# Modulated transformer block with two feed-forward layers and bidirectional gated-scan mixer

A Trainium2 kernel in raw Bass, and a series of changes to it. Each change is traced through the code, then its result is given.

The kernel normalizes and modulates 768 tokens, runs a feed-forward layer in two token groups, then a mixer over GLA pairs and HGRN heads in both directions, then a second feed-forward layer on the latent tokens. Weights are streamed through two slots per pair, and the scalar and vector engines split each into a high and a low part so that `product` issues three matmuls per term. The modulation vectors come in 36 blocks: the tensor engine's `ada` multiplies a block into `ada_row_ps`, the vector engine's `ada_take` copies it to `ada_row`, `ada_turn` turns it into `ada_ps`, and `ada_out` adds a bias and stores it in `mods`. The first eight blocks run in an opening loop; the others are placed by `ada_plan` inside the feed-forward phases. All order between engines is by semaphore counts, some of them raised by `SEED` at the start.

## The inputs

The reference program's inputs, by name, type and shape:

~~~text
x: float32 [1, 512, 1024]
c: float32 [1, 1024]
ctx: float32 [1, 256, 1024]
c_ctx: float32 [1024]
w_ada: float32 [1, 1024, 9216]
b_ada: float32 [1, 9216]
ln_gain: float32 [1, 3, 1024]
ln_bias: float32 [1, 3, 1024]
ffn1_w_in: float32 [1, 1024, 5632]
ffn1_w_out: float32 [1, 2816, 1024]
w_mix_in: float32 [1, 1024, 4128]
gla_a2_fwd: float32 [1, 16, 256]
gla_a2_bwd: float32 [1, 16, 256]
gla_a_bias_fwd: float32 [1, 256]
gla_a_bias_bwd: float32 [1, 256]
hgrn_lb_logits: float32 [2, 2, 512]
gla_norm_gain: float32 [1, 128]
hgrn_norm_gain: float32 [1, 128]
w_mix_out: float32 [1, 1024, 1024]
ffn2_w_in: float32 [1, 1024, 5632]
ffn2_w_out: float32 [1, 2816, 1024]
~~~

## The kernel

This version passes the check below. Parts that the changes do not touch are left out, as marked.

~~~python
from contextlib import ExitStack
import concourse.bass as bass
from concourse import mybir
F32 = mybir.dt.float32
F32R = mybir.dt.float32r
I32 = mybir.dt.int32
ALU = mybir.AluOpType
ACT = mybir.ActivationFunctionType
P = 128
D = 1024
KT = D // P
FF = 2816
CTX, SEQ = 256, 512
TOK = CTX + SEQ
TC, TL = CTX // P, SEQ // P
TT = TC + TL
CHUNK = 32
NCH = TOK // CHUNK
CPT = P // CHUNK
CC = CTX // CHUNK
LC = SEQ // CHUNK
ALPHA = 2.0 ** 0.25
GLA_PAIRS, HGRN_HEADS = 2, 4
C_GQ, C_GK, C_GV, C_GG, C_LR = 0, 256, 512, 1024, 1536
C_RQ, C_RFF, C_RFB, C_RI, C_RG = 1568, 2080, 2592, 3104, 3616
R_BADA, R_GBIAS, R_LB, R_GAIN, R_C = 0, 72, 76, 92, 94
N_ROWS = 110
SLOT = 8 * 256
# ... lines 29 to 31 left out
ADA_FIRST = 8
ADA_BLOCKS = 36
SEED = 1
class Steps:
    def __init__(self, sem, names_gla, names_hgrn):
        self.sem, self.names = sem, {"G": list(names_gla), "H": list(names_hgrn)}
        self.turn = 0
    def at(self, group, name):
        kind, n = group
        base = 0 if kind == "G" else GLA_PAIRS * len(self.names["G"])
        return base + n * len(self.names[kind]) + (self.names[kind].index(name) + 1)
    def before(self, group):
        kind, n = group
        base = 0 if kind == "G" else GLA_PAIRS * len(self.names["G"])
        return base + n * len(self.names[kind])
    def start(self, group):
        self.kind, self.turn = group[0], 0
    def done(self, ins, name):
        assert self.names[self.kind][self.turn] == name, (self.names[self.kind][self.turn], name)
        self.turn += 1
        ins.then_inc(self.sem, 1)
    def end(self):
        assert self.turn == len(self.names[self.kind])
def heads_of(kind):
    return ((0, 0, 64), (1, 64, 64)) if kind == "G" else ((0, 0, 128),)
def scan_tiles(d):
    return list(range(TT)) if d == 0 else list(range(TC))[::-1] + list(range(TC, TT))[::-1]
# ... lines 59 to 105 left out
def build(nc, t, out):
    with ExitStack() as ctx:
        def sb(name, shape, dt=F32, where=ctx):
            return where.enter_context(nc.sbuf_tensor(name, shape, dt))
        def sem(name):
            return ctx.enter_context(nc.semaphore(name))
# ... lines 112 to 119 left out
        hfull = work[:, 3 * D:4 * D].rearrange("p (k c) -> p k c", c=P)
        ident = sb("ident", [P, P])
        ones = sb("ones", [P, P])
        rows = sb("rows", [P, P])
# ... lines 124 to 140 left out
        def ffn_set(where, tag, n_hidden, n):
            return (sb(f"hid_hi_{tag}", [P, n_hidden, n], F32R, where),
                    sb(f"hid_lo_{tag}", [P, n_hidden, n], F32R, where),
                    sb(f"yT_{tag}", [P, KT, n], F32, where),
                    sb(f"glu_{tag}", [P, 4, n], F32, where))
        n1, n2 = FFN1_GROUPS[0][1] * P, SEQ
        with ExitStack() as s1:
            ffn1 = ffn_set(s1, "ffn1", max(FFN1_PARTS), n1)
            ada_slots = [sb("ada_block", [P, KT, 256], F32, s1)]
            ada_row = sb("ada_row", [2, 256], F32, s1)
        with ExitStack() as s0:
            ada_slots += [sb(f"ada_block{i}", [P, KT, 256], F32, s0) for i in range(1, 4)]
# ... lines 153 to 166 left out
        T = [work[:, i * TOK:(i + 1) * TOK] for i in range(5)]
# ... lines 168 to 174 left out
        psA = ctx.enter_context(nc.psum_tensor("psA", [P, 4, 512], F32))
        psX = ctx.enter_context(nc.psum_tensor("psX", [P, 4, 512], F32))
        turn = psX[:, 0:2, :].rearrange("p a b -> p (a b)")
        turn_y = psX[:, 2:4, :].rearrange("p a b -> p (a b)")
        ada_row_ps = psX[0:2, 3, 0:256]
        ada_ps = psX[:, 2, 0:4].rearrange("p (a b) -> p a b", b=2)
        def ada_slot(b):
            return ada_slots[0 if b is None else b % 4]
        def xn_of(q):
            glu = ffn1[3] if q < 2 * TT else ffn2[3]
            return xn if q % 2 == 0 else glu[:, :, :].rearrange("p a b -> p (a b)")[:, 0:D]
# ... lines 186 to 214 left out
        s_xnew = sem("x_updated")
        s_silu = sem("silu_ready")
        s_hf = sem("hidden_ready")
        s_hidhi = sem("hidden_hi_ready")
# ... lines 219 to 249 left out
        last_pair = pair - 1
        ada_plan, ada_after, block_at = {}, [], ADA_FIRST
        for name in "AB":
            for n, _, p_in, p_out, _, _ in ffn_phases[name]:
                for start, count in ((p_in, n // 2), (p_out, 4)):
                    if block_at + count > ADA_BLOCKS:
                        continue
                    extra = (ADA_BLOCKS - ADA_FIRST) - 25 > len(ada_plan)
                    ada_plan[start] = (block_at - start, block_at + count if extra else None)
                    block_at += count + extra
# ... lines 260 to 287 left out
        def slot_view(buf, k, c):
            return buf[:, 0:k * c].rearrange("p (k c) -> p k c", c=c)
        def halves(k):
            return (0, (k + 1) // 2), ((k + 1) // 2, k)
        def mix_group_pair(g):
            return mix_pair + 2 * g[1] + (2 * GLA_PAIRS if g[0] == "H" else 0)
        block = ctx.enter_context(nc.Block())
        @block.sync
        def _(sp):
            def slot_free(s, p):
                sp.wait_ge(s_lo[s], p + SEED)
            def ffn_loads(phases, wi, wo):
                for n, first, p_in, p_out, _, _ in phases:
# ... lines 301 to 315 left out
            def gain_bias(s):
                for dst, name in ((gain_b, "ln_gain"), (bias_b, "ln_bias")):
                    sp.dma_start(dst, t[name][s:s + 1, :].broadcast_to([P, D])).then_inc(s_gb, 16)
# ... lines 319 to 325 left out
            sp.dma_start(rows[R_C + 8:R_C + 16, :], t["c_ctx"]).then_inc(s_const, 16)
            sp.dma_start(ident[:, :], t["k_ident"]).then_inc(s_const, 16)
            sp.dma_start(ones[:, :], t["k_ones"]).then_inc(s_const, 16)
            sp.dma_start(cmask[:, :], t["k_cmask"]).then_inc(s_const, 16)
# ... lines 330 to 342 left out
            def mix_slot(s, p, *pieces):
                slot_free(s, p)
                if len(pieces) == 2:
                    for i, c0 in enumerate(pieces):
                        sp.dma_start(slot_view(w_raw[s], 2 * KT, P)[:, i * KT:(i + 1) * KT, :],
                                     wmi[:, :, bass.ds(c0, P)]).then_inc(s_loaded[s], 16)
                    return
                (c0, width), = pieces
                for a, b in halves(KT):
                    sp.dma_start(slot_view(w_raw[s], KT, width)[:, a:b, :],
                                 wmi[:, a:b, bass.ds(c0, width)]).then_inc(s_loaded[s], 16)
# ... lines 354 to 386 left out
        def _(pool):
# ... lines 388 to 390 left out
            def ada(b):
                if not isinstance(b, int):
                    pool.wait_ge(s_ada_done, b)
                elif b >= 4:
                    pool.wait_ge(s_ada_done, b if b >= ADA_FIRST else b - 3)
                first = isinstance(b, int) and b < ADA_FIRST
                pool.dma_start(ada_slot(b if first else None)[:, :, :], wad[:, :, bass.ds(b * 256, 256)]
                               ).then_inc(s_ada_first[b % 4] if first else s_ada_loaded, 16)
            for b in range(ADA_FIRST):
                ada(b)
            for name in "AB":
# ... lines 402 to 415 left out
        def _(act):
            def split_hi(s, p):
                act.wait_ge(s_loaded[s], p * 32 + 32)
                act.wait_ge(s_lo[s], p + SEED)
                act.wait_ge(s_done[s], p)
                nc.scalar.activation(w_hi[s][:, :], w_raw[s][:, :], ACT.Copy).then_inc(s_hi[s], 1)
            n_stat = [0]
            def std_of():
                n_stat[0] += 1
                act.wait_ge(s_stat, n_stat[0])
                nc.scalar.activation(std[:, :], mv[:, 1:2], ACT.Sqrt, bias=eps_ln[:, :]).then_inc(s_std, 1)
# ... lines 427 to 440 left out
            def norms(posts, pres):
                for i in range(max(len(posts), len(pres))):
                    if posts:
                        std_of()
                    if posts and pres and i:
                        modulate(pres[i - 1])
                    if pres:
                        std_of()
                    if not posts and i:
                        modulate(pres[i - 1])
                if pres:
                    modulate(pres[-1])
            def ffn(phases, bufs, n, gate_count, gated, segs):
                hid_hi, _, yT, glu = bufs
                sg, hf = glu[:, 0:2, :], glu[:, 2:4, :]
                for j, (tiles, _, p_in, p_out, i0, _) in enumerate(phases):
                    with act.Fori(0, tiles // 2) as i:
                        p = i + p_in
                        act.wait_ge(s_done[0], p + 1)
                        split_hi(0, p + 1)
                        act.wait_ge(s_hf, i * 2 + 2 * i0 + SEED)
                        for u in range(2):
                            nc.scalar.activation(sg[:, u, :], psA[:, u, 0:n], ACT.Silu).then_inc(s_silu, 1)
                        act.wait_ge(s_done[1], p + 1)
                        split_hi(1, p + 1)
                        for u in range(2):
                            act.wait_ge(s_hf, i * 2 + (2 * i0 + u + 1) + SEED)
                            nc.scalar.activation(hid_hi[:, bass.ds(i * 2 + u, 1), :], hf[:, u:u + 1, :],
                                                 ACT.Copy).then_inc(s_hidhi, 1)
                    def out_pair(p, u, d):
                        act.wait_ge(s_done[0], p + 1)
                        split_hi(0, p + 1)
                        act.wait_ge(s_done[1], p + 1)
                        if j == 0:
                            for v in range(2):
                                nc.scalar.activation(yT[:, bass.ds(d + v, 1), :], psA[:, 2 * u + v:2 * u + v + 1, 0:n],
                                                     ACT.Copy).then_inc(s_y0, 1)
# ... lines 478 to 488 left out
                act.wait_ge(s_scale, gate_count)
                act.wait_ge(s_y1, y1_after[phases[0][2]] + SEED)
                for k in range(KT):
                    for v, a, b in segs:
                        ins = nc.scalar.activation(yT[:, k, a:b], yT[:, k, a:b], ACT.Copy,
                                                   scale=gate_w[:, k, v:v + 1])
                ins.then_inc(s_ygate, 1)
            for ring in (s_silu, s_y0):
                act.sem_inc(ring, SEED)
            act.wait_ge(s_cols, 1)
            nc.scalar.activation(small[:, 0:16], cols[:, R_C:R_C + 16], ACT.Silu).then_inc(s_silu_c, 1)
# ... lines 500 to 514 left out
                def wait_self(name):
                    act.wait_ge(acs.sem, acs.at(g, name))
                def wait_dve(name):
                    act.wait_ge(dvs.sem, dvs.at(g, name))
                def wait_pe(name):
                    act.wait_ge(pes.sem, pes.at(g, name))
                def gating(d, s):
                    lat = slice(TC * P, TOK)
                    edge = CHUNK - 1 if d == 0 else 0
                    wait_dve(f"b{d}")
                    acs.done(nc.scalar.activation(qdec[d][:, :], T[4][:, lat], ACT.Exp, scale=s), f"eb{d}")
                    acs.done(nc.scalar.activation(T[0][:, lat], T[4][:, lat], ACT.Exp, scale=-s), f"einv{d}")
                    acs.done(nc.scalar.activation(
                        dec[d][:, :], T[4].rearrange("p (n c) -> p n c", c=CHUNK)[:, :, edge], ACT.Exp, scale=s),
                        f"dec{d}")
                    wait_dve(f"diff{d}")
                    acs.done(nc.scalar.activation(T[3], T[3], ACT.Exp, scale=s), f"tail{d}")
# ... lines 532 to 633 left out
        def _(dve):
            own = [0]
            def link(ins):
                own[0] += 1
                ins.then_inc(s_own, 1)
                dve.wait_ge(s_own, own[0])
            def split_lo(s, p):
                dve.wait_ge(s_hi[s], p + 1)
                nc.vector.tensor_tensor(w_lo[s][:, :], w_raw[s][:, :], w_hi[s][:, :].bitcast(F32),
                                        ALU.subtract).then_inc(s_lo[s], 1)
            def ada_take(b):
                dve.wait_ge(s_ada_done, b + 1)
                nc.vector.tensor_copy(ada_row[:, :], ada_row_ps).then_inc(s_ada_row, 1)
            def ada_out(b):
                dve.wait_ge(s_ada_turned, b + 1)
                bias = cols[:, bass.ds(b * 2, 2)].unsqueeze(2).to_broadcast([P, 2, 2])
                nc.vector.tensor_tensor(mods[:, bass.ds(b * 2, 2), :], ada_ps, bias, ALU.add).then_inc(s_ada_out, 1)
            n_stat = [0]
            def normalize(src, dst, done):
                for i in range(2):
                    ins = nc.vector.bn_stats(stats[:, 6 * i:6 * i + 6], src[:, i * 512:(i + 1) * 512])
                link(ins)
                n_stat[0] += 1
                nc.vector.bn_aggr(mv[:, :], stats[:, :]).then_inc(s_stat, 1)
                dve.wait_ge(s_stat, n_stat[0])
                dve.wait_ge(s_std, n_stat[0])
                link(nc.vector.reciprocal(rstd[:, :], std[:, :]))
                done(nc.vector.tensor_scalar(dst, src, mv[:, 0:1], rstd[:, 0:1], ALU.subtract, ALU.mult))
            def pre(q):
                tt, s = pre_jobs[q]
                if q > 1:
                    dve.wait_ge(s_turned, q - 1)
                normalize(xtok[:, tt, :], xn_of(q), lambda ins: ins.then_inc(s_xn, 1))
            def low_part(q):
                tt, s = pre_jobs[q]
                dve.wait_ge(s_hhi, q + 1)
                nc.vector.tensor_tensor(h_lo[:, :, tt * P:(tt + 1) * P], hfull,
                                        h_hi[:, :, tt * P:(tt + 1) * P].bitcast(F32), ALU.subtract).then_inc(s_h, 1)
# ... lines 672 to 683 left out
            def norms(posts, pres):
                for i in range(max(len(posts), len(pres))):
                    if posts:
                        post(posts[i])
                    if posts and pres and i:
                        low_part(pres[i - 1])
                    if pres:
                        pre(pres[i])
                    if not posts and i:
                        low_part(pres[i - 1])
                if pres:
                    low_part(pres[-1])
            def scale_of(s):
                dve.wait_ge(s_ada_out, min(12 * s + 8, ADA_BLOCKS))
                dve.wait_ge(s_mod, (0, TT, 2 * TT)[s])
                nc.vector.tensor_scalar(scale1[:, :, :], mods[:, 24 * s:24 * s + 8, :], 1.0, None,
                                        ALU.add).then_inc(s_scale, 1)
            def gate_of(s):
                dve.wait_ge(s_ada_out, 12 * s + 12)
                nc.vector.tensor_scalar(gate_w[:, :, :], mods[:, 24 * s + 16:24 * s + 24, :],
                                        1.0 if s == 1 else 0.5, None, ALU.mult).then_inc(s_scale, 1)
            def ffn(phases, bufs, n):
                hid_hi, hid_lo, yT, glu = bufs
                sg, hf = glu[:, 0:2, :], glu[:, 2:4, :]
                for j, (tiles, _, p_in, p_out, i0, _) in enumerate(phases):
                    with dve.Fori(0, tiles // 2) as i:
                        p = i + p_in
                        split_lo(0, p + 1)
                        if p_in in ada_plan:
                            ada_take(p + ada_plan[p_in][0])
                        dve.wait_ge(s_done[1], p + 1)
                        dve.wait_ge(s_hid, i * 2 + 2 * i0 + SEED)
                        for u in range(2):
                            dve.wait_ge(s_silu, i * 2 + (2 * i0 + u + 1) + SEED)
                            nc.vector.tensor_tensor(hf[:, u, :], psA[:, 2 + u, 0:n], sg[:, u, :],
                                                    ALU.mult).then_inc(s_hf, 1)
                        split_lo(1, p + 1)
                        for u in range(2):
                            dve.wait_ge(s_hidhi, i * 2 + (2 * i0 + u + 1))
                            nc.vector.tensor_tensor(hid_lo[:, bass.ds(i * 2 + u, 1), :], hf[:, u:u + 1, :],
                                                    hid_hi[:, bass.ds(i * 2 + u, 1), :].bitcast(F32),
                                                    ALU.subtract).then_inc(s_hid, 1)
                        if p_in in ada_plan:
                            ada_out(p + ada_plan[p_in][0])
                    if p_in in ada_plan and ada_plan[p_in][1] is not None:
                        ada_take(ada_plan[p_in][1])
                        ada_out(ada_plan[p_in][1])
                    def out_pair(p, u, d):
                        split_lo(0, p + 1)
                        if p_out in ada_plan:
                            ada_take(p + ada_plan[p_out][0])
                        dve.wait_ge(s_done[1], p + 1)
                        if j:
                            for v in range(2):
                                y = yT[:, bass.ds(d + v, 1), :]
                                nc.vector.tensor_tensor(y, psA[:, 2 * u + v:2 * u + v + 1, 0:n], y,
                                                        ALU.add).then_inc(s_y1, 1)
                    if j:
                        dve.wait_ge(s_y0, y0_after[p_out] + SEED)
                        dve.wait_ge(s_y1, y1_before[p_out] + SEED)
                    if p_out + 3 == last_pair:
                        for o in range(3):
                            out_pair(p_out + o, o % 2, 2 * o)
                            split_lo(1, p_out + o + 1)
                        dve.wait_ge(s_done[1], p_out + 4)
                        for v in range(2):
                            y = yT[:, 6 + v:7 + v, :]
                            nc.vector.tensor_tensor(y, psA[:, 2 + v:3 + v, 0:n], y, ALU.add).then_inc(s_y1, 1)
                    else:
                        with dve.Fori(0, 2) as hh:
                            for u in range(2):
                                p = hh * 2 + (p_out + u)
                                out_pair(p, u, hh * 4 + 2 * u)
                                split_lo(1, p + 1)
                                if p_out in ada_plan:
                                    ada_out(p + ada_plan[p_out][0])
                    if p_out in ada_plan and ada_plan[p_out][1] is not None:
                        ada_take(ada_plan[p_out][1])
                        ada_out(ada_plan[p_out][1])
            for ring in (s_lo[0], s_lo[1], s_hf, s_hid, s_y1):
                dve.sem_inc(ring, SEED)
            dve.wait_ge(s_cols_ps, 1)
            nc.vector.tensor_copy(cols[:, :], psX[:, 3, 0:N_ROWS]).then_inc(s_cols, 1)
            dve.wait_ge(s_cols, 1)
            lg = cols[:, R_LB:R_LB + 16].rearrange("p (d l h) -> p d l h", d=2, l=2)
            ex = small[:, 16:32].rearrange("p (d l h) -> p d l h", d=2, l=2)
            link(nc.vector.tensor_tensor(lb[:, :, :], lg[:, :, 0, :], lg[:, :, 1, :], ALU.max))
            for l in range(2):
                ins = nc.vector.tensor_tensor(ex[:, :, l, :], lg[:, :, l, :], lb[:, :, :], ALU.subtract)
            link(ins)
            dve.wait_ge(s_lbe, 1)
            link(nc.vector.tensor_tensor(lb1[:, :, :], ex[:, :, 0, :], ex[:, :, 1, :], ALU.add))
            link(nc.vector.reciprocal(lb1[:, :, :], lb1[:, :, :]))
            link(nc.vector.tensor_tensor(lb[:, :, :], ex[:, :, 0, :], lb1[:, :, :], ALU.mult))
            link(nc.vector.tensor_scalar(lb1[:, :, :], lb[:, :, :], -1.0, 1.0, ALU.mult, ALU.add))
            dve.wait_ge(s_x, 16 * (TT + 2 * TL + 1))
            for i in range(TL):
                x = xtok[:, TC + i, :]
                nc.vector.tensor_tensor(x[:, 0:512], x[:, 0:512], prow[i], ALU.add)
                ins = nc.vector.tensor_tensor(x[:, 512:D], x[:, 512:D], pcol, ALU.add)
            link(ins)
            for b in range(ADA_FIRST):
                ada_take(b)
                ada_out(b)
            scale_of(0)
            for s in range(2):
                split_lo(s, 0)
            norms([], range(TT))
            for g, (t0, nt) in enumerate(FFN1_GROUPS):
                ffn(ffn_phases["AB"[g]], ffn1, n1)
                if g == 0:
                    gate_of(0)
                    scale_of(1)
                norms(range(t0, t0 + nt), range(TT + t0, TT + t0 + nt))
            def mixer(g):
                kind, n = g
                dvs.start(g)
                p = mix_group_pair(g)
                def wait_self(name):
                    dve.wait_ge(dvs.sem, dvs.at(g, name))
                def wait_act(name):
                    dve.wait_ge(acs.sem, acs.at(g, name))
                def wait_pe(name):
                    dve.wait_ge(pes.sem, pes.at(g, name))
                dve.wait_ge(dvs.sem, dvs.before(g))
                dve.wait_ge(pes.sem, pes.before(g))
                dve.wait_ge(acs.sem, acs.before(g))
                if kind == "H":
                    nc.vector.tensor_copy(lbh[:, 0, :], lb[:, :, bass.ds(n, 1)].rearrange("p a b -> p (a b)"))
                    dvs.done(nc.vector.tensor_copy(lbh[:, 1, :], lb1[:, :, bass.ds(n, 1)].rearrange("p a b -> p (a b)")),
                             "lb")
                    wait_self("lb")
                split_lo(0, p + 1)
                split_lo(1, p + 1)
                for d in range(2):
                    lat = slice(TC * P, TOK)
                    edge = CHUNK - 1 if d == 0 else 0
                    if kind == "H":
                        wait_act(f"sig{d}")
                        if d == 1:
                            wait_act("tail0")
                            wait_self("tail0")
                        src = T[0] if d == 0 else tail[1][:, :]
                        dvs.done(nc.vector.tensor_scalar(T[0], src, lbh[:, 1, d:d + 1], lbh[:, 0, d:d + 1],
                                                         ALU.mult, ALU.add), f"f{d}")
                        wait_self(f"f{d}")
                        dvs.done(nc.vector.tensor_scalar(T[1], T[0], -1.0, 1.0, ALU.mult, ALU.add), f"k{d}")
                        wait_act(f"ln{d}")
                    else:
                        wait_act(f"z{d}")
                        if d == 1:
                            wait_act("tail0")
                            wait_self("tail0")
                        src = T[0] if d == 0 else tail[1][:, :]
                        dvs.done(nc.vector.tensor_scalar(T[3], src, 0.0, None, ALU.min), f"zm{d}")
                        wait_self(f"zm{d}")
# ... lines 840 to 853 left out
                def mask_tail(s):
                    for d in range(2):
                        m = 2 * s + d
                        wait_pe(f"T{m}")
                        if m >= 2:
                            wait_pe(f"U{m - 2}")
                        dvs.done(nc.vector.tensor_tensor(
                            kt4[d][:, :, :], psX[:, d, 0:P].unsqueeze(1).to_broadcast([P, CPT, P]),
                            cmask[:, :].unsqueeze(2).to_broadcast([P, CPT, P]), ALU.mult), f"kt{m}")
# ... lines 863 to 924 left out
                    wait_act(f"rinv{i}")
                    dvs.done(nc.vector.tensor_tensor(T[1][:, 0:SEQ], T[1][:, 0:SEQ], T[3][:, 0:SEQ], ALU.mult),
                             f"on{i}")
                    wait_self(f"on{i}")
                    dst = mT[:, 2 * n + i:2 * n + i + 1, :] if kind == "G" else mT[:, bass.ds(n + 4, 1), :]
                    dvs.done(nc.vector.tensor_tensor(dst, T[1][:, 0:SEQ].unsqueeze(1), gates[i][:, :].unsqueeze(1),
                                                     ALU.mult), f"m{i}")
                dvs.end()
            for pr in range(GLA_PAIRS):
                mixer(("G", pr))
            with dve.Fori(0, HGRN_HEADS) as h:
                mixer(("H", h))
            for k in range(KT):
                dve.wait_ge(s_mhi, k + 1)
                nc.vector.tensor_tensor(h_lo[:, k, TC * P:TOK], mT[:, k, :],
                                        h_hi[:, k, TC * P:TOK].bitcast(F32), ALU.subtract).then_inc(s_m, 1)
            gate_of(1)
            scale_of(2)
            for i in range(2):
                for s in range(2):
                    split_lo(s, mix_out_pair + i + 1)
            norms(range(TT, TT + TL), range(2 * TT, 2 * TT + TL))
            ffn(ffn_phases["F"], ffn2, n2)
            gate_of(2)
            norms(range(TT + TL, TT + 2 * TL), [])
        @block.tensor
        def _(pe):
            def product(dst, w_h, w_l, x_h, x_l, start, stop):
                nc.tensor.matmul(dst, w_l, x_h, start=start, stop=False)
                nc.tensor.matmul(dst, w_h, x_l, start=False, stop=False)
                return nc.tensor.matmul(dst, w_h, x_h, start=False, stop=stop)
            def project(s, view, c, width, cells):
                for dst, a, n in cells:
                    for k in range(KT):
                        ins = product(dst, view(w_hi[s])[:, k, c:c + width], view(w_lo[s])[:, k, c:c + width],
                                      h_hi[:, k, a:a + n], h_lo[:, k, a:a + n], k == 0, k == KT - 1)
                return ins
            def ada(b):
                first = isinstance(b, int) and b < ADA_FIRST
                w_a = ada_slot(b if first else None)
                if first:
                    pe.wait_ge(s_ada_first[b % 4], 16 * (b // 4 + 1))
                else:
                    pe.wait_ge(s_ada_loaded, b * 16 - 16 * (ADA_FIRST - 1))
                pe.wait_ge(s_ada_row, b)
                for k in range(KT):
                    ins = nc.tensor.matmul(ada_row_ps, small[:, k:16:KT], w_a[:, k, :], start=k == 0, stop=k == KT - 1)
                ins.then_inc(s_ada_done, 1)
            def ada_turn(b):
                pe.wait_ge(s_ada_row, b + 1)
                pe.wait_ge(s_ada_out, b)
                for j in range(2):
                    ins = nc.tensor.matmul(ada_ps[:, j, :], ada_row[:, j * P:(j + 1) * P], ident[0:2, 0:2],
                                           start=True, stop=True)
                ins.then_inc(s_ada_turned, 1)
            def pre(q):
                pe.wait_ge(s_xn, q + 1)
                pe.wait_ge(s_mod, q)
                for k in range(KT):
                    ins = nc.tensor.transpose(turn[:, k * P:(k + 1) * P], xn_of(q)[:, k * P:(k + 1) * P], ident[:, :])
                ins.then_inc(s_turned, 1)
            def post(q, yT, c0):
                pe.wait_ge(s_r, q)
                for k in range(KT):
                    ins = nc.tensor.transpose(turn_y[:, k * P:(k + 1) * P], yT[:, k, c0:c0 + P], ident[:, :])
                ins.then_inc(s_yturned, 1)
            def norms(posts, pres, yT=None):
                for i in range(len(posts) or len(pres)):
                    if posts and i == 0:
                        post(posts[0], yT, 0)
                    if i + 1 < len(posts):
                        post(posts[i + 1], yT, (i + 1) * P)
                    if pres:
                        pre(pres[i])
            def ffn(phases, bufs, n, c0):
                hid_hi, hid_lo, yT, _ = bufs
                view = lambda w: slot_view(w, KT, 256)
                for j, (tiles, _, p_in, p_out, i0, _) in enumerate(phases):
                    if j:
                        pe.wait_ge(s_y0, y0_after[p_in] + SEED)
                        pe.wait_ge(s_y1, y1_before[p_in] + SEED)
                    with pe.Fori(0, tiles // 2) as i:
                        p = i + p_in
                        for s, free in ((0, s_silu), (1, s_hf)):
                            pe.wait_ge(s_lo[s], p + 1 + SEED)
                            pe.wait_ge(free, i * 2 + 2 * i0 + SEED)
                            for u in range(2):
                                ins = project(s, view, u * P, P, [(psA[:, 2 * s + u, 0:n], c0, n)])
                            ins.then_inc(s_done[s], 1)
                            if s == 0 and p_in in ada_plan:
                                ada(p + ada_plan[p_in][0])
                        if p_in in ada_plan:
                            ada_turn(p + ada_plan[p_in][0])
                    if p_in in ada_plan and ada_plan[p_in][1] is not None:
                        ada(ada_plan[p_in][1])
                        ada_turn(ada_plan[p_in][1])
                    pe.wait_ge(s_silu, 2 * i0 + tiles + SEED)
                    def out_pair(p, u):
                        kk = tiles // 2
                        for s in range(2):
                            pe.wait_ge(s_lo[s], p + 1 + SEED)
                            pe.wait_ge(s_hid, 2 * i0 + (kk, tiles)[s] + SEED)
                            for v in range(2):
                                for k in range(kk):
                                    hk = s * kk + k
                                    c = slice(v * P, (v + 1) * P)
                                    ins = product(psA[:, 2 * u + v, 0:n], slot_view(w_hi[s], kk, 256)[:, k, c],
                                                  slot_view(w_lo[s], kk, 256)[:, k, c], hid_hi[:, hk, :],
                                                  hid_lo[:, hk, :], hk == 0, hk == tiles - 1)
                            ins.then_inc(s_done[s], 1)
                            if s == 0 and p_out in ada_plan:
                                ada(p + ada_plan[p_out][0])
                        if p_out in ada_plan:
                            ada_turn(p + ada_plan[p_out][0])
                    with pe.Fori(0, 2) as hh:
                        for u in range(2):
                            p = hh * 2 + (p_out + u)
                            if j == 0:
                                pe.wait_ge(s_y0, hh * 4 + y0_wait[p_out][u] + SEED)
                            else:
                                pe.wait_ge(s_y1, hh * 4 + y1_wait[p_out][u] + SEED)
                            out_pair(p, u)
                    if p_out in ada_plan and ada_plan[p_out][1] is not None:
                        ada(ada_plan[p_out][1])
                        ada_turn(ada_plan[p_out][1])
            pe.wait_ge(s_const, 16 * 13)
            nc.tensor.transpose(psX[:, 3, 0:N_ROWS], rows[0:N_ROWS, :], ident[0:N_ROWS, 0:N_ROWS]).then_inc(s_cols_ps, 1)
            pe.wait_ge(s_silu_c, 1)
            for b in range(ADA_FIRST):
                ada(b)
                ada_turn(b)
            norms([], range(TT))
            pe.wait_ge(s_h, TT)
            for g, (t0, nt) in enumerate(FFN1_GROUPS):
                ffn(ffn_phases["AB"[g]], ffn1, n1, t0 * P)
                pe.wait_ge(s_ygate, g + 1)
                pe.wait_ge(s_ada_out, ada_after[g])
                norms(range(t0, t0 + nt), range(TT + t0, TT + t0 + nt), ffn1[2])
            def mixer(g):
                kind, n = g
                pes.start(g)
                p = mix_group_pair(g)
                heads = heads_of(kind)
                def wait_act(name):
                    pe.wait_ge(acs.sem, acs.at(g, name))
                def wait_dve(name):
                    pe.wait_ge(dvs.sem, dvs.at(g, name))
                def all_tokens(bank):
                    return [(psA[:, bank, 0:n1], 0, n1), (psA[:, bank + 1, 0:n1], n1, n1)]
                def wait_before():
                    pe.wait_ge(acs.sem, acs.before(g))
                    pe.wait_ge(dvs.sem, dvs.before(g))
                one = lambda w: slot_view(w, KT, P)
                second = lambda w: slot_view(w, 2 * KT, P)[:, KT:2 * KT, :]
                wide = lambda w: slot_view(w, KT, 256)
                x_all = [(psX[:, 0, 0:n1], 0, n1), (psX[:, 1, 0:n1], n1, n1)]
                pe.wait_ge(s_lo[0], p + 1 + SEED)
                if kind == "H":
                    project(0, one, 0, P, all_tokens(0)).then_inc(s_done[0], 1)
                    pe.wait_ge(s_lo[1], p + 1 + SEED)
                    project(1, one, 0, P, all_tokens(2)).then_inc(s_done[1], 1)
                    wait_before()
                    pe.wait_ge(s_lo[0], p + 2 + SEED)
                    project(0, one, 0, P, x_all).then_inc(s_done[0], 1)
                    pe.wait_ge(s_lo[1], p + 2 + SEED)
                    project(1, one, 0, P, [(psX[:, 2, :], TC * P, SEQ)])
                    project(1, second, 0, P, [(psX[:, 3, :], TC * P, SEQ)]).then_inc(s_done[1], 1)
                else:
                    ins = project(0, one, 0, P, all_tokens(0))
                    if n == 0:
                        ins = project(0, second, 0, P, [(psA[:, 2, :], TC * P, SEQ)])
                    ins.then_inc(s_done[0], 1)
                    pe.wait_ge(s_lo[1], p + 1 + SEED)
                    if n == 0:
                        wait_before()
                        low = lambda w: slot_view(w, KT, 32)
                        ins = project(1, low, 0, 32, [(psX[0:32, i, 0:n1], i * n1, n1) for i in range(2)])
                    else:
                        ins = project(1, one, 0, P, [(psA[:, 2, :], TC * P, SEQ)])
                    ins.then_inc(s_done[1], 1)
                    wait_before()
                    pe.wait_ge(s_lr, 1)
                    pe.wait_ge(s_a2, 32)
                    for d in range(2):
                        for i in range(2):
                            ins = nc.tensor.matmul(psX[:, 2 * d + i, 0:n1], a2[d][:, n * P:(n + 1) * P],
                                                   lr[:, i * n1:(i + 1) * n1], start=True, stop=True)
                        pes.done(ins, f"z{d}")
                    wait_act("q")
                    pe.wait_ge(s_lo[0], p + 2 + SEED)
                    for i in range(2):
                        ins = project(0, wide, i * P, P, all_tokens(2 * i))
                    ins.then_inc(s_done[0], 1)
                    wait_act("z1")
                    pe.wait_ge(s_lo[1], p + 2 + SEED)
                    for i in range(2):
                        ins = project(1, wide, i * P, P, [(psX[:, 2 + i, :], TC * P, SEQ)])
                    ins.then_inc(s_done[1], 1)
                for i, _, _ in heads:
# ... lines 1124 to 1126 left out
                    for tt in range(TT):
                        dst = psX[:, tt // 4, (tt % 4) * P:(tt % 4 + 1) * P]
                        ins = nc.tensor.transpose(dst, vf[:, tt * P:(tt + 1) * P], ident[:, :])
                    pes.done(ins, f"vT{i}")
                wait_act(f"vt{heads[-1][0]}b")
                def turn_tail(m):
                    s, d = m // 2, m % 2
                    if s == 0:
                        wait_dve(f"tail{d}")
                    else:
                        wait_dve(f"kt{m - 2}")
                    tt = scan_tiles(d)[s]
                    pes.done(nc.tensor.transpose(psX[:, d, 0:P], tail[d][:, tt * P:(tt + 1) * P], ident[:, :]),
                             f"T{m}")
                turn_tail(0)
                for m in range(2 * TT):
# ... lines 1143 to 1149 left out
                    for c in range(CPT):
                        for i, p0, pn in heads:
                            ins = nc.tensor.matmul(psA[p0:p0 + pn, 2 * (s % 2) + d, c * P:(c + 1) * P],
                                                   kt4[d][:, c, p0:p0 + pn], vtok[i][:, tt, :],
                                                   start=True, stop=True, skip_group_check=True)
                    pes.done(ins, f"U{m}")
                wait_dve("qdec1")
# ... lines 1157 to 1159 left out
                for at, (tt, i) in enumerate(seq):
                    _, p0, pn = heads[i]
                    cols_t = slice(tt * P, (tt + 1) * P)
                    for d in range(2):
                        if at:
                            wait_dve(f"am{seq[at - 1][0]}{seq[at - 1][1]}{d}")
                        pes.done(nc.tensor.matmul(psA[:, 2 + d, 0:P], kinv[d][p0:p0 + pn, cols_t],
                                                  qdec[d][p0:p0 + pn, cols_t], start=True, stop=True), f"att{tt}{i}{d}")
                    o = psX[:, 2 + i, :]
                    for d in range(2):
                        wait_dve(f"am{tt}{i}{d}")
                        ins = nc.tensor.matmul(o[:, cols_t], vtok[i][:, TC + tt, :], attT[:, d, :],
                                               start=d == 0, stop=False, skip_group_check=True)
                        if d == 0:
                            pes.done(ins, f"intra{tt}{i}0")
                    for d in range(2):
                        for c in range(CPT):
                            ch = tt * CPT + c
                            m = ch if d == 0 else LC - 1 - ch
                            cc = slice(ch * CHUNK, (ch + 1) * CHUNK)
                            ins = nc.tensor.matmul(o[:, cc], St[d][p0:p0 + pn, m, :], qdec[d][p0:p0 + pn, cc],
                                                   start=False, stop=True, skip_group_check=True)
                    pes.done(ins, f"o{tt}{i}")
                for i, _, _ in heads:
                    wait_act(f"sq{i}")
                    pes.done(nc.tensor.matmul(psX[:, i, :], ones[:, :], T[0][:, 0:SEQ], start=True, stop=True),
                             f"ms{i}")
                pes.end()
# ... lines 1188 to 1194 left out
            for i in range(2):
                for s in range(2):
                    pe.wait_ge(s_lo[s], mix_out_pair + i + 1 + SEED)
                    if i:
                        pe.wait_ge(s_mo, 2 * s + 2)
# ... lines 1200 to 1209 left out
def position_rows():
    import numpy as np
    quarter = D // 4
    omega = np.float32(1.0) / np.power(np.float32(10000.0), np.arange(quarter, dtype=np.float32) / np.float32(quarter))
    def emb(n):
        a = np.arange(n).astype(np.float32)[:, None] * omega.astype(np.float32)[None, :]
        return np.concatenate([np.sin(a), np.cos(a)], axis=-1).astype(np.float32)
    return emb(SEQ // 64), np.tile(emb(64), (2, 1))
def constants():
# ... lines 1219 to 1223 left out
    return {
# ... lines 1225 to 1227 left out
        "k_smask": np.tile(starts[None, :], (P, 1)).astype(mybir.dt.np(mybir.dt.bfloat16)),
# ... lines 1229 to 1232 left out
def kernel(**inputs):
# ... lines 1234 to 1246 left out
    tensors = {n: nc.dram_tensor(n, a.shape, mybir.dt.from_np(a.dtype), kind="ExternalInput").ap()
               for n, a in arrays.items()}
    out = nc.dram_tensor("out", (SEQ, D), F32, kind="ExternalOutput").ap()
# ... lines 1250 to 1253 left out
~~~

## The check

Each version is built for the chip and then run in the instruction-level simulator with its race detector on. The run must end, and the outputs must be finite and agree with the reference within bounds. A version can fail by a data race (a PSUM bank conflict among them), a semaphore race, a deadlock, NaN or inf, wrong values, a read of memory that it has not written, or a refusal by the build. The simulator fills memory that was never written with NaN and refuses most reads of bytes that still belong to an earlier tile.

## Change 1, to the kernel above

~~~diff
--- before.py
+++ after.py
@@ -1018,7 +1018,6 @@
                     if p_in in ada_plan and ada_plan[p_in][1] is not None:
                         ada(ada_plan[p_in][1])
                         ada_turn(ada_plan[p_in][1])
-                    pe.wait_ge(s_silu, 2 * i0 + tiles + SEED)
                     def out_pair(p, u):
                         kk = tiles // 2
                         for s in range(2):
~~~

The change removes the tensor engine's wait on `s_silu` between the hidden-tile loop and the output pairs of `ffn`. Two things are to be checked: whether the last multiply into `hf` has read `psA` banks 2 and 3 before `out_pair` writes them, and whether the last `Silu` has read `psA` banks 0 and 1 before the first `out_pair` writes them.

The multiplies into `hf` read `psA[:, 2 + u, 0:n]`, and output pair `u = 1` is the first to write banks 2 and 3. Ahead of it stands the `s = 1` half of `out_pair(p_out, 0)`, which waits for `s_hid` at `2 * i0 + tiles + SEED`. Each such count is a subtract behind `s_hidhi`, whose copy waits for the multiply's own `s_hf`. This place holds.

The `s = 0` half of the first pair writes banks 0 and 1. The last trip's two `Silu` reads raise `s_silu` to `2 * i0 + tiles + SEED`; inside the loop the tensor engine waited for two fewer. After the loop its remaining waits are `s_lo[0]`, whose `split_hi` precedes those `Silu`; `s_hid` at half the tiles, which earlier trips supply; and `s_y0` or `s_y1`, whose counts in this phase follow this very pair. Inside the loop, a planned `ada_turn` waits for an `ada_take` that stands ahead of the trip's `s_silu` waits on the vector engine, and for an earlier block's `ada_out`.

An extra `ada_plan` block would carry the order, but only 28 - 25 = 3 entries have one, two entries to a phase. In later hidden loops the read and the write are unordered, and the Trainium skill's PSUM page calls two engines in one bank and quadrant at the same time a bank collision.

Verdict: it fails with a data race.

Result: the version failed with a data race.

~~~text
PsumBankConflict: PSUM bank conflict (core 0): PE WRITE(psA) and the earlier Activation READ(psA) both use PSUM bank 0, partitions 0-31, and nothing orders them: the earlier instruction is Activation instruction #235 and engine PE is only synchronized with Activation instructions through #234. Two engines may not access one 2048-byte PSUM bank within the same 32-partition quadrant at the same time, reads included and whether or not their bytes overlap (here partitions 0-127 on Activation and 0-127 on PE): the bank is one single-ported RAM per partition and the hardware does not arbitrate. On trn2 the NEFF runs to completion and NRT reports TRAINIUM_NC_ERROR_TYPE_PSUM_COLLISION (NRT_EXEC_COMPLETED_WITH_ERR, code 1004), a colliding read can return corrupted data and a colliding Activation or DVE write is mostly dropped; measured for every pairing of a PE write, an Activation read or write and a DVE read or write in one block, clean across quadrants and across banks. Order the two with a semaphore wait, or put them on different banks. (neuron-cc's scheduler fences such pairs, in a pass concourse does not run; Tile serializes the accesses to each PSUM bank.)
[cut]
~~~

## Change 2, to the kernel above

~~~diff
--- before.py
+++ after.py
@@ -974,8 +974,7 @@
                 pe.wait_ge(s_ada_row, b + 1)
                 pe.wait_ge(s_ada_out, b)
                 for j in range(2):
-                    ins = nc.tensor.matmul(ada_ps[:, j, :], ada_row[:, j * P:(j + 1) * P], ident[0:2, 0:2],
-                                           start=True, stop=True)
+                    ins = nc.tensor.transpose(ada_ps[:, j, :], ada_row[:, j * P:(j + 1) * P], ident[0:2, 0:2])
                 ins.then_inc(s_ada_turned, 1)
             def pre(q):
                 pe.wait_ge(s_xn, q + 1)
~~~

The change replaces the two identity matmuls in `ada_turn` with two calls of `nc.tensor.transpose` on the same operands. Two things are to be checked: whether a transpose of a two-partition `ada_row` slice with `ident[0:2, 0:2]` fills `ada_ps[:, j, :]` with the same values, and whether the second transpose leaves the first one's columns in that `psX` bank intact for `ada_out`.

`ada_row` has two partitions, so `ada_row[:, j * P:(j + 1) * P]` is [2, 128]. The matmul takes it as the stationary operand and yields its transpose times `ident[0:2, 0:2]`, a [128, 2] result; a tensor-engine transpose is that same product in transpose mode. `ada_row`, `ident` and `psX` are all F32, so each element is a whole word and keeps its type. The kernel already uses the form on a partial partition range: `rows[0:N_ROWS, :]` with `ident[0:N_ROWS, 0:N_ROWS]`. The values are the same.

`ada_ps` is `psX[:, 2, 0:4]`, with columns 0 and 1 for `j = 0` and 2 and 3 for `j = 1`, all in one 2 KiB bank. The PSUM page of the Trainium skill states that a starting write clears status bits over the bank, not data, and that transposes packed in one bank are safe because nothing accumulates. The sum that does accumulate, `ada_row_ps`, lies in bank 3 of `psX`. The first pair of columns survives, and `then_inc(s_ada_turned, 1)` still sits on the second instruction, ahead of `ada_out`.

Verdict: it passes the check.

Result: the version passed the check.

## Change 3, to the kernel above

~~~diff
--- before.py
+++ after.py
@@ -784,7 +784,9 @@
             link(ins)
             for b in range(ADA_FIRST):
                 ada_take(b)
-                ada_out(b)
+                if b:
+                    ada_out(b - 1)
+            ada_out(ADA_FIRST - 1)
             scale_of(0)
             for s in range(2):
                 split_lo(s, 0)
~~~

The change makes the vector engine's opening loop run `ada_out` one block behind `ada_take`, while the tensor engine's loop keeps its order. Two things are to be checked: whether `ada_take(b)` overwrites `ada_row` only after `ada_turn(b - 1)` has read it, and whether the waits on `s_ada_done`, `s_ada_row`, `s_ada_turned` and `s_ada_out` can all be met in the new order.

The tensor engine issues `ada(0)`, `ada_turn(0)`, `ada(1)`, `ada_turn(1)` and so on. `ada_take(b)` waits for `s_ada_done` at `b + 1`, which the last matmul of `ada(b)` raises. `ada_turn(b - 1)` stands before `ada(b)` in that stream, and the Trainium skill's TensorE page states that matmuls complete in program order. The count therefore covers the reads of `ada_row` by `ada_turn(b - 1)`, without any help from `ada_out`.

The vector engine issues `ada_take(0)`, `ada_take(1)`, `ada_out(0)`, `ada_take(2)`, `ada_out(1)`, ending with `ada_take(7)`, `ada_out(6)`, `ada_out(7)`. `ada_turn(0)` needs `s_ada_row` at 1 and `s_ada_out` at 0; `ada(1)` needs `s_ada_row` at 1. Both follow from `ada_take(0)`. `ada_turn(1)` needs `s_ada_row` at 2 and `s_ada_out` at 1, given by `ada_take(1)` and then `ada_out(0)`, which needs only `ada_turn(0)`. In general `ada_turn(b)` needs `ada_take(b)` and `ada_out(b - 1)`, both before `ada_take(b + 1)`. `ada_turn(7)` gets counts 8 and 7, `ada_out(7)` makes 8, and `scale_of(0)` proceeds.

Verdict: it passes the check.

Result: the version passed the check.

## Change 4, to the kernel above

~~~diff
--- before.py
+++ after.py
@@ -1052,7 +1052,9 @@
             pe.wait_ge(s_silu_c, 1)
             for b in range(ADA_FIRST):
                 ada(b)
-                ada_turn(b)
+                if b:
+                    ada_turn(b - 1)
+            ada_turn(ADA_FIRST - 1)
             norms([], range(TT))
             pe.wait_ge(s_h, TT)
             for g, (t0, nt) in enumerate(FFN1_GROUPS):
~~~

The change makes the tensor engine's opening loop run `ada_turn` one block behind `ada`, while the vector engine's loop keeps its order. Two things are to be checked: whether `ada(b)` and `ada_turn(b - 1)` can each start without a count from `ada_take` or `ada_out` that comes later, and whether `ada_row` still holds block `b - 1` when `ada_turn(b - 1)` reads it.

The tensor engine now issues `ada(0)`, `ada(1)`, `ada_turn(0)`, `ada(2)`, `ada_turn(1)`, up to `ada(7)`, `ada_turn(6)`, `ada_turn(7)`. The vector engine issues `ada_take(0)`, `ada_out(0)`, `ada_take(1)`, `ada_out(1)`. `ada(1)` waits for `s_ada_row` at 1, which `ada_take(0)` gives from `s_ada_done` at 1. `ada_turn(0)` then needs `s_ada_row` at 1 and `s_ada_out` at 0. It releases `ada_out(0)`, after which `ada_take(1)` finds `s_ada_done` already at 2. `ada(2)` needs `s_ada_row` at 2 and `ada_turn(1)` needs 2 and `s_ada_out` at 1, all now present. Each later `b` repeats this with the counts raised by one, and `ada_turn(7)` needs 8 and 7, from `ada_take(7)` and `ada_out(6)`.

`ada_row` is overwritten by `ada_take(b)`, and `s_ada_done` at `b + 1` can arrive before `ada_turn(b - 1)` has run. On the vector engine, however, `ada_out(b - 1)` stands in front of `ada_take(b)` and waits for `s_ada_turned` at `b`, the increment on the last matmul of `ada_turn(b - 1)`. Block `b - 1` stays in place until it has been read.

Verdict: it passes the check.

Result: the version passed the check.
